# A change to a kernel

A Trainium2 kernel in Tile. Each change is traced through the code before it is run; then its result is given, and at the end why.

## The inputs

From the reference program:

~~~python
D_MODEL = 1024
BATCH = 1
SEQ = 512
DEPTH = 2
GRID_W = 64
CTX_LEN = 256
HEAD_DIM = 64
N_Q_HEADS = 8
N_KV_HEADS = 2
ATTN_WIDTH = N_Q_HEADS * HEAD_DIM
KV_WIDTH = 2 * N_KV_HEADS * HEAD_DIM
CONV_CH = D_MODEL - ATTN_WIDTH
CONF_K = 31
ROPE_AXIS_DIM = HEAD_DIM // 2
ROPE_THETA = 10000.0
Q_BLOCK = 128
EVEN_IN = ATTN_WIDTH + KV_WIDTH + 2 * CONV_CH
SC_K = 3
N_EXPERTS = 16
EC_CAPACITY = 2
EXPERT_FF = 1024
N_MOD = 6
EPS = 1e-6
N_EVEN = (DEPTH + 1) // 2
N_ODD = DEPTH // 2
kernel_name = "hybrid_attn_conformer_shortconv_ec_moe_dit"
_drawn_inputs = setup_inputs
def setup_inputs(seed: int = 0) -> dict:
    key = jax.random.key(seed)
    ks = iter(jax.random.split(key, 32))
    def nrm(shape, s):
        return jax.random.normal(next(ks), shape, jnp.float32) * s
    def gain(shape):
        return 1.0 + nrm(shape, 0.1)
    L, D, E, F = DEPTH, D_MODEL, N_EXPERTS, EXPERT_FF
    return {
        "x": nrm((BATCH, SEQ, D), 1.0),
        "c": nrm((BATCH, D), 1.0),
        "ctx": nrm((BATCH, CTX_LEN, D), 1.0),
        "c_ctx": nrm((D,), 1.0),
        "ada_w": nrm((L, D, N_MOD * D), 0.5 * D ** -0.5),
        "ada_b": nrm((L, N_MOD * D), 0.1),
        "norm1_g": gain((L, D)),
        "norm2_g": gain((L, D)),
        "ev_w_in": nrm((N_EVEN, D, EVEN_IN), D ** -0.5),
        "ev_q_g": gain((N_EVEN, HEAD_DIM)),
        "ev_k_g": gain((N_EVEN, HEAD_DIM)),
        "ev_conv_w": nrm((N_EVEN, CONF_K, CONV_CH), CONF_K ** -0.5),
        "ev_conv_b": nrm((N_EVEN, CONV_CH), 0.02),
        "ev_ln_g": gain((N_EVEN, CONV_CH)),
        "ev_ln_b": nrm((N_EVEN, CONV_CH), 0.02),
        "ev_w_out": nrm((N_EVEN, ATTN_WIDTH + CONV_CH, D), (ATTN_WIDTH + CONV_CH) ** -0.5),
        "sc_w_in": nrm((N_ODD, D, 3 * D), D ** -0.5),
        "sc_conv_w": nrm((N_ODD, SC_K, D), SC_K ** -0.5),
        "sc_w_out": nrm((N_ODD, D, D), D ** -0.5),
        "moe_w_r": nrm((L, D, E), D ** -0.5),
        "moe_w_gate": nrm((L, E, D, F), D ** -0.5),
        "moe_w_up": nrm((L, E, D, F), D ** -0.5),
        "moe_w_down": nrm((L, E, F, D), F ** -0.5),
        "final_g": gain((D,)),
    }
def setup_inputs(seed=0):
    import zlib
    import numpy as np
    out = dict(_drawn_inputs(seed))
    spreads = {}
    factors = {'ctx': 5.438,
     'ev_q_g': 8.0,
     'ev_k_g': 8.0,
     'ev_conv_b': 8.0,
     'ev_ln_g': 2.944,
     'ev_ln_b': 8.0}
    for name, (base, spread) in spreads.items():
        noise = np.random.default_rng([zlib.crc32(name.encode()), seed]).standard_normal(out[name].shape)
        drawn = base * np.exp(spread * noise) if base else spread * noise
        out[name] = jnp.asarray(drawn.astype(out[name].dtype))
    for name, factor in factors.items():
        out[name] = (out[name] * factor).astype(out[name].dtype)
    return out
~~~

## The kernel

This version passes the check below. Parts that the changes do not touch are left out, as marked.

~~~python
from contextlib import ExitStack
import concourse.bass as bass
import concourse.tile as tile
from concourse import mybir
from concourse.masks import make_identity
from concourse._compat import with_exitstack
F32 = mybir.dt.float32
F32R = mybir.dt.float32r
I32 = mybir.dt.int32
U32 = mybir.dt.uint32
AF = mybir.ActivationFunctionType
OP = mybir.AluOpType
AX = mybir.AxisListType
D = 1024
S = 512
KD = D // 128
NT = S // 128
NCTX = 2
NE = 16
EPS = 1e-6
TAPS = 31
PADW = 544
@with_exitstack
def backbone(ctx, tc, x, c, cx, c_ctx, ada_w, ada_b, norm1_g, norm2_g, ev_w_in, ev_q_g, ev_k_g,
             ev_conv_w, ev_conv_b, ev_ln_g, ev_ln_b, ev_w_out, sc_w_in, sc_conv_w, sc_w_out,
             moe_w_r, moe_w_gate, moe_w_up, moe_w_down, final_g, rope_cos, rope_sin, out):
    nc = tc.nc
    pe, act, dve, pool = nc.tensor, nc.scalar, nc.vector, nc.gpsimd
    ctx.enter_context(tc.manual_schedule())
    keep = ctx.enter_context(tc.tile_pool(name="keep", bufs=1))
    ringp = ctx.enter_context(tc.tile_pool(name="ringp", bufs=4))
    bigp = ctx.enter_context(tc.tile_pool(name="bigp", bufs=9))
    wp = ctx.enter_context(tc.tile_pool(name="wp", bufs=3))
    tp = ctx.enter_context(tc.tile_pool(name="tp", bufs=7))
    cp = ctx.enter_context(tc.tile_pool(name="cp", bufs=6))
    pp = ctx.enter_context(tc.tile_pool(name="pp", bufs=6))
    sp = ctx.enter_context(tc.tile_pool(name="sp", bufs=4))
    psum = ctx.enter_context(tc.tile_pool(name="psum", bufs=1, space=bass.MemoryType.PSUM))
    cnt = [0]
    def nm(p):
        cnt[0] += 1
        return f"{p}{cnt[0]}"
    def T(shape, dt=F32):
        return tp.tile(shape, dt, tag="t", name=nm("t"))
    def BIG(shape, dt=F32):
        return bigp.tile(shape, dt, tag="big", name=nm("big"))
    def W(shape, dt=F32):
        return wp.tile(shape, dt, tag="w", name=nm("w"))
    def P3(shape, dt=F32):
        return pp.tile(shape, dt, tag="p", name=nm("p"))
    def C4(shape, dt=F32):
        return cp.tile(shape, dt, tag="c", name=nm("c"))
    def RING(shape):
        return ringp.tile(shape, F32, tag="ring", name=nm("ring"))
    slots = [0]
    def SLOT(shape):
        slots[0] += 1
        i = (slots[0] - 1) % 14
        return RING(shape) if i < 4 else W(shape) if i < 7 else BIG(shape)
    def PA(shape):
        return psum.tile(shape, F32, tag="pa", name=nm("pa"), bufs=2)
    def PB(shape):
        return psum.tile(shape, F32, tag="pb", name=nm("pb"), bufs=4)
    def SM(shape, dt=F32, tag="sm", bufs=24):
        return sp.tile(shape, dt, tag=tag, name=nm("sm"), bufs=bufs)
    def K(shape, name, dt=F32):
        return keep.tile(shape, dt, tag=name, name=name)
    def bcast_rows(src, n):
        return bass.AP(tensor=src.tensor, offset=src.offset, ap=[[0, 128], [1, n]])
    hall = K([128, NT, D], "hall")
    h = [hall[:, t] for t in range(NT)]
    for t in range(NT):
        nc.sync.dma_start(h[t], x[0, t * 128:(t + 1) * 128, :])
    va = T([128, 128])
    act.dma_start(va[0:96], ada_b.rearrange("l (j p) -> (l j) p", p=128))
    act.dma_start(va[96:112], norm1_g.rearrange("l (j p) -> (l j) p", p=128))
# ... lines 77 to 86 left out
    qkg = K([128, 128], "qkg")
    pool.dma_start(qkg[:, 0:64], bcast_rows(ev_q_g, 64))
    pool.dma_start(qkg[:, 64:128], bcast_rows(ev_k_g, 64))
    cst = K([128, 2, NT, 32], "cst")
    pool.dma_start(cst[:, 0], rope_cos.rearrange("(t p) f -> p t f", p=128))
    pool.dma_start(cst[:, 1], rope_sin.rearrange("(t p) f -> p t f", p=128))
    wr = K([128, 2, KD, NE], "wr")
    for l in range(2):
        pool.dma_start(wr[:, l], moe_w_r[l].rearrange("(k p) e -> p k e", p=128))
    wra = K([128, KD, 32], "wra")
    pool.memset(wra, 0.0)
    ident = K([128, 128], "ident")
    make_identity(nc, ident)
    ones = K([128, 128], "ones")
    dve.memset(ones, 1.0)
    G5 = K([128, D], "G5")
    iota = K([128, S], "iota")
    pool.iota(iota, pattern=[[1, S]], base=0, channel_multiplier=0, allow_small_or_imprecise_dtypes=True)
    def vec_T(src, n, name):
        p = PB([128, 128])
        pe.transpose(p[:, 0:n], src[0:n, :], ident[0:n, 0:n])
        dst = K([128, n], name)
        dve.tensor_copy(dst, p[:, 0:n])
        return dst
# ... lines 111 to 118 left out
    def ada_finish(l, r, ps):
        st = T([128, 4, 128])
        act.copy(st, ps.rearrange("p (a b) -> p a b", b=128))
        pt = PB([128, 4, 4, 32])
        for cb in range(4):
            pe.transpose(pt[:, cb], st[:, cb, :], ident)
        for b in range(2 if l == 0 and r == 0 else 1):
            dve.tensor_tensor(
                mT[l][b][:, r * 16:(r + 1) * 16].rearrange("p (g a) -> p a g", a=4),
                pt[:, :, :, b],
                vaT[:, l * 48 + r * 16:l * 48 + (r + 1) * 16].rearrange("p (g a) -> p a g", a=4),
                op=OP.add)
    def ada_chunk(l, r, k):
        w = RING([128, 2048])
        nc.sync.dma_start(w, ada_w[l, k * 128:(k + 1) * 128, r * 2048:(r + 1) * 2048])
        return w
    def ada_vec_steps(l, rounds):
        for r in rounds:
            acc = [C4([128, 512]) for _ in range(4)]
            for k in range(KD):
                w = ada_chunk(l, r, k)
                for g in range(4):
                    wg = w[:, g * 512:(g + 1) * 512]
                    if k == 0:
                        dve.tensor_scalar(acc[g], wg, csil[:, k, 0:1], None, op0=OP.mult)
                    else:
                        dve.scalar_tensor_tensor(acc[g], wg, csil[:, k, 0:1], acc[g], op0=OP.mult, op1=OP.add)
                yield
            yield
            ps = PB([128, 512])
            for g in range(4):
                pe.matmul(ps[32 * g:32 * g + 32, :], ones[:, 0:32], acc[g], start=True, stop=True,
                          tile_position=(0, 32 * g))
            ada_finish(l, r, ps)
    def ada_steps(jobs, ahead):
        ws = {}
        ps = None
        for i, (l, r, k) in enumerate(jobs):
            for n in range(i, min(i + ahead + 1, len(jobs))):
                if n not in ws:
                    ws[n] = ada_chunk(*jobs[n])
            w = ws.pop(i)
            if k == 0:
                ps = PB([128, 512])
            for g in range(4):
                pe.matmul(ps[32 * g:32 * g + 32, :], csil[:, k, :], w[:, g * 512:(g + 1) * 512],
                          start=(k == 0), stop=(k == KD - 1), tile_position=(0, 32 * g))
            if k == KD - 1:
                ada_finish(l, r, ps)
            yield
    def mod_scale(l, b, g0, s0, name):
        a = K([128, KD], name)
        dve.scalar_tensor_tensor(a, mT[l][b][:, s0 * 8:s0 * 8 + 8], 1.0, vaT[:, g0:g0 + 8],
                                 op0=OP.add, op1=OP.mult)
        return a
    def row_bcast(col, dst):
        for half in range(2):
            p = PB([128, 4, 128])
            for j in range(4):
                dg = T([128, 128])
                dve.tensor_scalar(dg, ident, col[:, half * 4 + j:half * 4 + j + 1], None, op0=OP.mult)
                pe.matmul(p[:, j], ones, dg, start=True, stop=True)
            act.copy(dst[half], p.rearrange("p a b -> p (a b)"))
    def gate_rows(l):
        G2 = [C4([128, 512]) for _ in range(2)]
        row_bcast(mT[l][0][:, 16:24], G2)
        return G2
    def router_setup(l):
        a2 = mod_scale(l, 0, 112 + l * 8, 4, f"a2_{l}")
        sh2 = mT[l][0][:, 24:32]
        for k in range(KD):
            pool.tensor_scalar(wra[:, k, 0:NE], wr[:, l, k], a2[:, k:k + 1], None, op0=OP.mult)
        pc = PB([128, NE])
        for k in range(KD):
            pe.matmul(pc, sh2[:, k:k + 1].to_broadcast([128, 128]), wr[:, l, k], start=(k == 0), stop=(k == KD - 1))
        cb = SM([128, NE])
        dve.tensor_copy(cb, pc)
        return a2, sh2, cb
    def newton(v, ss, inv, n):
        dve.tensor_scalar(v, ss, inv, EPS, op0=OP.mult, op1=OP.add)
        ii = SM([128, n], I32, tag=f"nt{n}", bufs=4)
        dve.tensor_scalar(ii, v.bitcast(I32), 1, None, op0=OP.logical_shift_right)
        y = SM([128, n], tag=f"nt{n}", bufs=4)
        dve.tensor_scalar(y.bitcast(I32), ii, -1.0, float(0x5F3759DF), op0=OP.mult, op1=OP.add)
        dve.tensor_scalar(v, v, -0.5, None, op0=OP.mult)
        t = SM([128, n], tag=f"nt{n}", bufs=4)
        for _ in range(3):
            dve.tensor_tensor(t, y, y, op=OP.mult)
            dve.tensor_tensor(t, t, v, op=OP.mult)
            dve.scalar_tensor_tensor(y, t, 1.5, y, op0=OP.add, op1=OP.mult)
        return y
    def rms_rstd(tiles):
        n = len(tiles)
        ss = SM([128, n])
        for i, a in enumerate(tiles):
            junk = PA([128, D])
            act.activation(junk, a, AF.Square, accum_out=ss[:, i:i + 1])
        v = SM([128, n], tag=f"nt{n}", bufs=4)
        return newton(v, ss, 1.0 / D, n)
    def normalise(tiles, dst):
        rstd = rms_rstd(tiles)
        for i, a in enumerate(tiles):
            dve.tensor_scalar(dst[i], a, rstd[:, i:i + 1], None, op0=OP.mult)
    def split(hi, lo, src):
        act.copy(hi, src)
        pool.tensor_tensor(lo, src, hi.bitcast(F32), op=OP.subtract)
    def norm_T(xr, n, a, sh, hi, lo, hook=None, ks=range(KD), lag=2):
        w = n * 128
        for k in ks:
# ... lines 228 to 236 left out
        if hook:
            for k in range(KD - lag, KD):
                hook(k)
    def mm3(o, terms, first=True, last=True):
        n = len(terms)
        for i, (ah, al, bh, bl) in enumerate(terms):
            pe.matmul(o, ah, bh, start=first and i == 0, stop=False)
            pe.matmul(o, ah, bl, start=False, stop=False)
            pe.matmul(o, al, bh, start=False, stop=last and i == n - 1)
    def load_piece(src, c0, slot=None):
        w = (slot or RING)([128, KD, 256])
        nc.sync.dma_start(w, src[:, c0:c0 + 256].rearrange("(k p) n -> p k n", p=128))
        return w
    def split_cols(w, j):
        hl = W([128, 2, KD, 128], F32R)
        split(hl[:, 0], hl[:, 1], w[:, :, j * 128:(j + 1) * 128])
        return hl[:, 0], hl[:, 1]
    def split_rows(w, kh):
        hl = W([128, 2, 4, 256], F32R)
        split(hl[:, 0], hl[:, 1], w[:, kh * 4:(kh + 1) * 4, :])
        return hl[:, 0], hl[:, 1]
    def run_units(units, ahead=2, done=None):
        done = done or {}
        for i in range(min(ahead, len(units))):
            if i not in done:
                done[i] = units[i][0]()
        for i, (_, run) in enumerate(units):
            if i + ahead < len(units):
                done[i + ahead] = units[i + ahead][0]()
            run(done.pop(i))
    def chan_mm(p, w, Hh, Hl, mid=None):
        for kh in range(2):
            mm3(p, [(w[0][:, k], w[1][:, k], Hh[k], Hl[k]) for k in range(kh * 4, kh * 4 + 4)],
                first=(kh == 0), last=(kh == 1))
            if kh == 0 and mid:
                mid()
    def tok_mm(p, w, kh, Zh, Zl, n, mid=None):
        for t in range(n):
            ts_ = slice(t * 128, (t + 1) * 128)
            mm3(p[:, t], [(Zh[kh * 4 + k][:, ts_], Zl[kh * 4 + k][:, ts_], w[0][:, k], w[1][:, k])
                          for k in range(4)], first=(kh == 0 and t % 2 == 0), last=(kh == 1 and t % 2 == 1))
# ... lines 278 to 280 left out
    for _ in ada_steps([(0, 0, k) for k in range(KD)], 0):
        pass
    adas = ada_steps([(0, r, k) for r in (1, 2) for k in range(KD)] + [(1, 0, k) for k in range(KD)], 2)
    def fill(n):
        for _ in range(n):
            next(adas, None)
# ... lines 287 to 294 left out
    hnh = [BIG([128, 4, S], F32R) for _ in range(2)]
    hnl = [BIG([128, 4, S], F32R) for _ in range(2)]
    Hh = [hnh[k // 4][:, k % 4] for k in range(KD)]
    Hl = [hnl[k // 4][:, k % 4] for k in range(KD)]
    raws = {"u0": pu0, "g0": pg0}
    first = {}
    def first_mm(p, w):
        def f(k):
            mm3(p, [(w[0][:, k], w[1][:, k], Hh[k], Hl[k])], first=(k == 0), last=(k == KD - 1))
        return f
# ... lines 305 to 309 left out
    def conv_steps():
        for j in range(4):
            while gpads[j] is None:
                yield
            pair = [C4([128, S]), C4([128, S])]
            gp = gpads[j]
            accs[j] = pair[0]
            dve.tensor_scalar(pair[0], gp[:, 0:S], vcT[:, j:j + 1], vbT[:, j:j + 1], op0=OP.mult, op1=OP.add)
            dve.tensor_scalar(pair[1], gp[:, 1:1 + S], vcT[:, 4 + j:5 + j], None, op0=OP.mult)
            yield
            for k in range(2, TAPS):
                acc = pair[k % 2]
                dve.scalar_tensor_tensor(acc, gp[:, k:k + S], vcT[:, k * 4 + j:k * 4 + j + 1], acc,
                                         op0=OP.mult, op1=OP.add)
                yield
            dve.tensor_tensor(pair[0], pair[0], pair[1], op=OP.add)
            yield
    conv = conv_steps()
    def taps(n):
        for _ in range(n):
            next(conv, None)
    qt = BIG([128, NT, 512])
    kvt = BIG([128, NT + NCTX, 256])
    ck = {}
    def need(name, c0):
        def f():
            raws[name] = load_piece(win, c0)
        return f
    def glu_units(j):
        def run_u(w):
            if j == 0:
                ck["u"] = first_p
                return
            ck["u"] = PB([128, S])
            chan_mm(ck["u"], w, Hh, Hl)
        def run_g(w):
            psg = PB([128, S])
            chan_mm(psg, w, Hh, Hl)
            sg = T([128, S])
            act.activation(sg, psg, AF.Sigmoid)
            gp = gpads[j] = C4([128, PADW])
            pool.memset(gp[:, 0:15], 0.0)
            pool.memset(gp[:, 15 + S:PADW], 0.0)
            dve.tensor_tensor(gp[:, 15:15 + S], ck["u"], sg, op=OP.mult)
        return [(lambda: split_cols(raws[f"u{j // 2}"], j % 2), run_u),
                (lambda: split_cols(raws[f"g{j // 2}"], j % 2), run_g)]
    def ctx_prep():
        xc = BIG([128, 2, D])
        xc1 = [xc[:, t] for t in range(NCTX)]
        normalise(hch, xc1)
        ck["h"] = BIG([128, KD, 256], F32R)
        ck["l"] = BIG([128, KD, 256], F32R)
        def flip_ctx(k):
            norm_T(xc1, NCTX, ac, mT[0][1][:, 0:8], lambda k: ck["h"][:, k], lambda k: ck["l"][:, k], ks=[k])
        return [lambda k=k: flip_ctx(k) for k in range(KD)]
    def kv_unit(kh):
        def run(w):
            if kh == 0:
                ck["p"] = PA([128, NT, 256])
                ck["c"] = PA([128, NCTX, 256])
            tok_mm(ck["p"], w, kh, Hh, Hl, NT)
            tok_mm(ck["c"], w, kh, [ck["h"][:, k] for k in range(KD)], [ck["l"][:, k] for k in range(KD)], NCTX)
            if kh == 1:
                act.copy(kvt[:, 0:NT], ck["p"])
                act.copy(kvt[:, NT:NT + NCTX], ck["c"])
        return (lambda: split_rows(raws["kv"], kh), run)
    def q_unit(i, kh):
        def run(w):
            if kh == 0:
                ck["p"] = PA([128, NT, 256])
            tok_mm(ck["p"], w, kh, Hh, Hl, NT)
            if kh == 1:
                act.copy(qt[:, :, i * 256:(i + 1) * 256], ck["p"])
        return (lambda: split_rows(raws[f"q{i}"], kh), run)
    rs = {}
    def head_rstd(tag, srcs, nhead):
        n = len(srcs) * nhead
        ss = SM([128, n], tag=f"ss{tag}", bufs=1)
        for t, a in enumerate(srcs):
            sq = T([128, nhead, 64])
            act.activation(sq, a.rearrange("p (a b) -> p a b", b=64), AF.Square)
            dve.tensor_reduce(ss[:, t * nhead:(t + 1) * nhead], sq, axis=AX.X, op=OP.add)
        vv = SM([128, n], tag=f"nt{tag}", bufs=1)
        rs[tag] = SM([128, n], tag=f"rs{tag}", bufs=1)
        dve.tensor_copy(rs[tag], newton(vv, ss, 1.0 / 64, n))
    def k_stats():
        head_rstd("k", [kvt[:, t, 0:128] for t in range(NT + NCTX)], 2)
    def q_stats(half):
        head_rstd(f"q{half}", [qt[:, t, half * 256:(half + 1) * 256] for t in range(NT)], 4)
    tabs = []
    def rope_tables():
        for i in range(2):
            tb = G5[:, i * 512:(i + 1) * 512].rearrange("p (a b c) -> p a b c", a=4, b=NT)
            g1 = qkg[:, i * 64:i * 64 + 32]
            g2 = qkg[:, i * 64 + 32:i * 64 + 64]
            for n_, (cs, g) in enumerate(((0, g1), (1, g2), (0, g2), (1, g1))):
                pool.tensor_tensor(tb[:, n_], cst[:, cs], g[:, None, :].to_broadcast([128, NT, 32]), op=OP.mult)
            tabs.append(tb)
    def rope(x1, x2, tb, u, d1, d2):
        pool.tensor_tensor(u[0], x1, tb[0], op=OP.mult)
        pool.tensor_tensor(u[1], x2, tb[1], op=OP.mult)
        pool.tensor_tensor(u[2], x2, tb[2], op=OP.mult)
        pool.tensor_tensor(u[3], x1, tb[3], op=OP.mult)
        pool.tensor_tensor(d1, u[0], u[1], op=OP.subtract)
        pool.tensor_tensor(d2, u[2], u[3], op=OP.add)
    KT = [BIG([128, 2, NT * 128 + NCTX * 128], F32R) for _ in range(2)]
    QT = [BIG([128, 4, S], F32R) for _ in range(2)]
    NK = NT + NCTX
    def k_prep():
        kn = P3([128, NK, 2, 64])
        dve.tensor_tensor(kn, kvt[:, :, 0:128].rearrange("p t (a b) -> p t a b", b=64),
                          rs["k"].rearrange("p (t a) -> p t a", a=2)[:, :, :, None].to_broadcast([128, NK, 2, 64]),
                          op=OP.mult)
        kr = P3([128, NK, 2, 64])
        dve.tensor_tensor(kr[:, NT:].rearrange("p t a b -> p (t a) b"), kn[:, NT:].rearrange("p t a b -> p (t a) b"),
                          qkg[:, 64:128][:, None, :].to_broadcast([128, 2 * NCTX, 64]), op=OP.mult)
        for a in range(2):
            u = T([128, 4, NT, 32])
            rope(kn[:, 0:NT, a, 0:32], kn[:, 0:NT, a, 32:64], [tabs[1][:, i] for i in range(4)],
                 [u[:, i] for i in range(4)], kr[:, 0:NT, a, 0:32], kr[:, 0:NT, a, 32:64])
        def halves_k(t):
            k2 = T([128, 2, 2, 2, 64], F32R)
            src = kr[:, t][:, :, None, :].to_broadcast([128, 2, 2, 64])
            dve.tensor_copy(k2[:, :, 0], src)
            dve.tensor_tensor(k2[:, :, 1], src, k2[:, :, 0].bitcast(F32), op=OP.subtract)
            return lambda: flip_k(t, k2)
        def flip_k(t, k2):
            p = PB([128, 2, 2, 128])
            for kv in range(2):
                for i in range(2):
                    pe.transpose(p[:, kv, i], k2[:, kv, i].bitcast(F32).rearrange("p a b -> p (a b)"), ident)
            for kv in range(2):
                act.copy(KT[kv][:, :, t * 128:(t + 1) * 128], p[:, kv])
        return [lambda t=t: halves_k(t) for t in range(NK)]
    def q_prep(t, half):
        hs = slice(half * 4, half * 4 + 4)
        qq = P3([128, 2, 4, 64])
        qn, qr = qq[:, 0], qq[:, 1]
        dve.tensor_tensor(qn, qt[:, t].rearrange("p (a b) -> p a b", b=64)[:, hs],
                          rs[f"q{half}"][:, t * 4:t * 4 + 4][:, :, None].to_broadcast([128, 4, 64]), op=OP.mult)
        u = T([128, 4, 4, 32])
        rope(qn[:, :, 0:32], qn[:, :, 32:64], [tabs[0][:, i, t][:, None, :].to_broadcast([128, 4, 32]) for i in range(4)],
             [u[:, i] for i in range(4)], qr[:, :, 0:32], qr[:, :, 32:64])
        def halves_q():
            q2 = T([128, 4, 2, 64], F32R)
            dve.tensor_copy(q2[:, :, 0], qr)
            dve.tensor_tensor(q2[:, :, 1], qr, q2[:, :, 0].bitcast(F32), op=OP.subtract)
            return lambda: flip_q(q2)
        def flip_q(q2):
            p = PB([128, 4, 128])
            for i in range(4):
                pe.transpose(p[:, i], q2[:, i].bitcast(F32).rearrange("p a b -> p (a b)"), ident)
            act.copy(QT[half][:, :, t * 128:(t + 1) * 128], p)
        return halves_q
    units = (glu_units(0) + glu_units(1) + [kv_unit(0), kv_unit(1), q_unit(0, 0), q_unit(0, 1)] + glu_units(2)
             + [q_unit(1, 0), q_unit(1, 1)] + glu_units(3))
    later = []
    def advance(limit=None):
        todo = later[:limit]
        del later[:len(todo)]
        new = []
        for f in todo:
            g = f()
            if g:
                new += g if isinstance(g, list) else [g]
        later.extend(new)
    hooks = {0: [need("kv", 512), ctx_prep], 1: [need("q0", 0), rope_tables], 3: [need("u1", 1024)],
             4: [need("g1", 1536)], 5: [k_stats, k_prep], 6: [need("q1", 256)],
             7: [lambda: q_stats(0), lambda: q_prep(0, 0), lambda: q_prep(1, 0)],
             8: [lambda: q_prep(2, 0), lambda: q_prep(3, 0)],
             11: [lambda: q_stats(1)], 12: [lambda: q_prep(0, 1), lambda: q_prep(1, 1)]}
    def wrap(i, u):
        def run(w):
            fill(1)
            u[1](w)
            advance(4)
            for f in hooks.get(i, []):
                g = f()
                if g:
                    later.extend(g if isinstance(g, list) else [g])
            taps(9 if i < 12 else 5)
        return (u[0], run)
    run_units([wrap(i, u) for i, u in enumerate(units)], done=first)
    mh = BIG([128, 4, S], F32R)
    ml = BIG([128, 4, S], F32R)
    gh = BIG([128, 4, S], F32R)
    gl = BIG([128, 4, S], F32R)
    def ln_steps():
        pm = PB([128, S])
        for j in range(4):
            pe.matmul(pm, ones, accs[j], start=(j == 0), stop=(j == 3))
        yield
        pv = None
        for j in range(4):
            dve.scalar_tensor_tensor(accs[j], pm, -1.0 / S, accs[j], op0=OP.mult, op1=OP.add)
            if j % 2:
                yield
        pv = PB([128, S])
        for j in range(4):
            sq = T([128, S])
            act.activation(sq, accs[j], AF.Square)
            pe.matmul(pv, ones, sq, start=(j == 0), stop=(j == 3))
            if j % 2:
                yield
        vv, yy, t2 = (T([128, S]) for _ in range(3))
        dve.tensor_scalar(vv, pv, 1.0 / S, EPS, op0=OP.mult, op1=OP.add)
        dve.tensor_scalar(t2.bitcast(I32), vv.bitcast(I32), 1, None, op0=OP.logical_shift_right)
        yield
        dve.tensor_scalar(yy.bitcast(I32), t2.bitcast(I32), -1.0, float(0x5F3759DF), op0=OP.mult, op1=OP.add)
        dve.tensor_scalar(vv, vv, -0.5, None, op0=OP.mult)
        yield
        for _ in range(3):
            dve.tensor_tensor(t2, yy, yy, op=OP.mult)
            yield
            dve.tensor_tensor(t2, t2, vv, op=OP.mult)
            dve.scalar_tensor_tensor(yy, t2, 1.5, yy, op0=OP.add, op1=OP.mult)
            yield
        for j in range(4):
            dve.tensor_tensor(accs[j], accs[j], yy, op=OP.mult)
            yield
        yield "tail"
        for j in range(4):
            act.activation(accs[j], accs[j], AF.Silu, scale=vbT[:, 4 + j:5 + j], bias=vbT[:, 8 + j:9 + j])
            act.copy(gh[:, j], accs[j])
            dve.tensor_tensor(gl[:, j], accs[j], gh[:, j].bitcast(F32), op=OP.subtract)
    ln = ln_steps()
    steps = [(pr, t, hh) for pr in range(4) for t in range(NT) for hh in (2 * pr, 2 * pr + 1)]
    st = {}
    sums = {}
    def score(i):
        pr, t, hh = steps[i]
        ts_ = slice(t * 128, (t + 1) * 128)
        if i % 8 == 0:
            sums[pr] = SM([128, 8], tag="sums", bufs=2)
        s_ = PA([128, 2, 512])
        sf = s_.rearrange("p a b -> p (a b)")[:, 0:NK * 128]
        for b0, b1 in ((0, 512), (512, NK * 128)):
            for n_ in range(2):
                pe.matmul(sf[:, b0:b1], QT[hh // 4][:, hh % 4, ts_], KT[pr // 2][:, n_, b0:b1],
                          start=(n_ == 0), stop=(n_ == 1))
        st_ = SM([128, 2], bufs=8, tag="soft")
        dve.tensor_reduce(st_[:, 0:1], sf, axis=AX.X, op=OP.max)
        dve.tensor_scalar(st_[:, 1:2], st_[:, 0:1], -0.125, None, op0=OP.mult)
        st[i] = (sf, st_)
    def expo(i):
        pr = steps[i][0]
        sf, st_ = st[i]
        p_ = P3([128, NK * 128])
        act.activation(p_, sf, AF.Exp, scale=0.125, bias=st_[:, 1:2], accum_out=sums[pr][:, i % 8:i % 8 + 1])
        st[i] = [p_, None]
    def flip(i):
        p_ = st[i][0]
        pt = P3([128, NK, 128])
        p1 = PB([128, 4, 128])
        for kt in range(4):
            pe.transpose(p1[:, kt], p_[:, kt * 128:(kt + 1) * 128], ident)
        act.copy(pt[:, 0:4], p1)
        p2 = PB([128, 2, 128])
        for kt in range(2):
            pe.transpose(p2[:, kt], p_[:, (4 + kt) * 128:(5 + kt) * 128], ident)
        act.copy(pt[:, 4:6], p2)
        st[i][1] = pt
    pos = {}
    def apply_v(i):
        pr, t, hh = steps[i]
        kv = pr // 2
        if t == 0:
            pos[pr] = PB([128, S])
        po = pos[pr]
        ts_ = slice(t * 128, (t + 1) * 128)
        for kt in range(NK):
            for n_ in range(2):
                pe.matmul(po[64 * n_:64 * n_ + 64, ts_], kvt[:, kt, 128 + kv * 64:192 + kv * 64],
                          st[i - 1 + n_][1][:, kt], start=(kt == 0), stop=(kt == NK - 1),
                          tile_position=(0, 64 * n_))
        if t == NT - 1:
            rinv = SM([128, 8], tag="rinv", bufs=2)
            dve.reciprocal(rinv, sums[pr])
            rw = T([128, NT, 2, 64])
            dve.tensor_copy(rw, rinv.rearrange("p (q a) -> p q a", a=2)[:, :, :, None].to_broadcast([128, NT, 2, 64]))
            rr = PB([128, S])
            for q in range(NT):
                pe.matmul(rr[:, q * 128:(q + 1) * 128], rw[:, q].rearrange("p a b -> p (a b)"), ident,
                          start=True, stop=True)
            rb = T([128, S])
            act.copy(rb, rr)
            o = T([128, S])
            dve.tensor_tensor(o, po, rb, op=OP.mult)
            act.copy(mh[:, pr], o)
            dve.tensor_tensor(ml[:, pr], o, mh[:, pr].bitcast(F32), op=OP.subtract)
    ns = len(steps)
    wout = {}
    score(0)
    score(1)
    fill(2)
    expo(0)
    tail = False
    for i in range(ns):
        if i + 1 < ns:
            expo(i + 1)
        if i + 2 < ns:
            score(i + 2)
        flip(i)
        if i and i % 2 == 0:
            apply_v(i - 1)
        advance(1)
        if i % 2 and i < 12:
            fill(1)
        if i in (3, 5):
            later.append(q_prep(i // 2 + 1, 1))
        if i < 14:
            taps(2)
        if i == 14:
            taps(124)
        if i >= 14 and not tail:
            tail = next(ln) == "tail"
        if i == 20:
            wout["G2"] = gate_rows(0)
        if i == 21:
            wout["r"] = router_setup(0)
        if i == 24:
            wout[0] = load_piece(ev_w_out[0], 0)
            wout[1] = load_piece(ev_w_out[0], 256)
            wout["s"] = {n_: split_rows(wout[n_], 0) for n_ in range(2)}
    apply_v(ns - 1)
    fill(48)
    for _ in ln:
        pass
    def out_proj(l, wout, zh, zl, ow, G2, before=(), done=None):
        ssp = SM([128, 4, NT], tag="ssp", bufs=1)
        pa = {}
        ps = {}
        def unit(i, kh):
            def prep():
                if i not in ow:
                    ow[i] = load_piece(wout, i * 256)
                return split_rows(ow[i], kh)
            def run(w):
                cs = slice(i * 256, (i + 1) * 256)
                if kh == 0:
                    pa[i] = PA([128, NT, 256])
                tok_mm(pa[i], w, kh, zh, zl, NT)
                for f, j in after.get((i, kh), ()):
                    f(j)
                if kh == 0:
                    return
                o = [T([128, 2, 256]) for _ in range(2)]
                for th in range(2):
                    dve.tensor_tensor(o[th], pa[i][:, 2 * th:2 * th + 2],
                                      G2()[i // 2][:, (i % 2) * 256:(i % 2) * 256 + 256][:, None, :].to_broadcast([128, 2, 256]), op=OP.mult)
                    dve.tensor_tensor(hall[:, 2 * th:2 * th + 2, cs], hall[:, 2 * th:2 * th + 2, cs], o[th],
                                      op=OP.add)
                    for t in (2 * th, 2 * th + 1):
                        act.activation(o[th][:, t % 2], h[t][:, cs], AF.Square, accum_out=ssp[:, i, t:t + 1])
            return prep, run
        hT = {}
        def logits_flip(i):
            for k in (2 * i, 2 * i + 1):
                p = PB([128, S])
                for t in range(NT):
                    pe.transpose(p[:, t * 128:(t + 1) * 128], h[t][:, k * 128:(k + 1) * 128], ident)
                hT[k] = T([128, S])
                (act.copy if k % 2 else dve.tensor_copy)(hT[k], p)
        def logits_mm(i):
            if i == 0:
                ps["l"] = PB([128, 128])
            pl = ps["l"]
            for k in (2 * i, 2 * i + 1):
                for t in range(NT):
                    pe.matmul(pl[32 * t:32 * t + 32, :], wra[:, k], hT[k][:, t * 128:(t + 1) * 128],
                              start=(k == 0), stop=(k == KD - 1), tile_position=(0, 32 * t))
        after = {(1, 1): [(logits_flip, 0)], (2, 0): [(logits_mm, 0), (logits_flip, 1)], (3, 0): [(logits_mm, 1)],
                 (3, 1): [(logits_flip, 2)]}
# ... lines 683 to 686 left out
        return ssp, ps["l"]
    zh = [mh[:, k] for k in range(4)] + [gh[:, k] for k in range(4)]
    zl = [ml[:, k] for k in range(4)] + [gl[:, k] for k in range(4)]
    route0 = out_proj(0, ev_w_out[0], zh, zl, {0: wout[0], 1: wout[1]}, lambda: wout["G2"],
                      done=wout["s"])
    def moe(l, setup, route):
        a2, sh2, cb = setup
        ssp, pl = route
        lg = T([128, 128])
        act.copy(lg, pl)
        pt = PB([128, NT, 32])
        pe.transpose(pt.rearrange("p a b -> p (a b)"), lg, ident)
        ss = SM([128, NT])
        dve.tensor_reduce(ss, ssp.rearrange("p a b -> p b a"), axis=AX.X, op=OP.add)
        rstd = newton(SM([128, NT], tag="nt4", bufs=4), ss, 1.0 / D, NT)
        lt = SM([128, NT, NE], tag="af", bufs=2)
        dve.tensor_tensor(lt, pt[:, :, 0:NE], rstd[:, :, None].to_broadcast([128, NT, NE]), op=OP.mult)
        dve.tensor_tensor(lt, lt, cb[:, None, :].to_broadcast([128, NT, NE]), op=OP.add)
        mx = SM([128, NT])
        dve.tensor_reduce(mx, lt, axis=AX.X, op=OP.max)
        af = SM([128, NT, NE], tag="af", bufs=2)
        dve.tensor_tensor(af, lt, mx[:, :, None].to_broadcast([128, NT, NE]), op=OP.subtract)
        act.activation(af, af, AF.Exp)
        sm = SM([128, NT])
        dve.tensor_reduce(sm, af, axis=AX.X, op=OP.add)
        rc = SM([128, NT])
        dve.reciprocal(rc, sm)
        dve.tensor_tensor(af, af, rc[:, :, None].to_broadcast([128, NT, NE]), op=OP.mult)
        pq = PB([128, S])
        for t in range(NT):
            pe.transpose(pq[0:NE, t * 128:(t + 1) * 128], af[:, t], ident)
        work = [T([128, S]) for _ in range(2)]
        dve.tensor_copy(work[0][0:NE], pq[0:NE])
        xr = [BIG([128, 2, D]) for _ in range(2)]
        xr2 = [xr[t // 2][:, t % 2] for t in range(NT)]
        for t in range(NT):
            act.activation(xr2[t], h[t], AF.Copy, scale=rstd[:, t:t + 1])
        gd = SM([128, 128], tag="gd", bufs=2)
        ix = SM([128, 64], U32, tag="ix", bufs=1)
        idd = SM([128, 128], tag="gd", bufs=2)
        for r in range(8):
            g8 = gd[0:NE, r * 8:(r + 1) * 8]
            src, dst = work[r % 2][0:NE], work[1 - r % 2][0:NE]
            dve.max(out=g8, in_=src)
            if r < 7:
                dve.match_replace(out=dst, in_to_replace=g8, in_values=src, imm_value=-1.0)
# ... lines 733 to 736 left out
        pg = PB([128, 2, NE])
        pe.transpose(pg[:, 0], gd[0:NE], ident[0:NE, 0:NE])
        pe.transpose(pg[:, 1], idd[0:NE], ident[0:NE, 0:NE])
        gateT = SM([128, NE], tag="gateT", bufs=1)
        dve.tensor_copy(gateT, pg[:, 0])
        isel = SM([128, NE // 2], tag="isel", bufs=1)
        pgi = pg[:, 1].rearrange("p (a b) -> p a b", b=2)
        dve.tensor_copy(isel[0:64], pgi[0:64, :, 0])
        dve.tensor_copy(isel[64:128], pgi[64:128, :, 1])
        def gather(pair):
            C = P3([128, S])
            dve.tensor_scalar(C, iota, isel[:, pair:pair + 1], None, op0=OP.is_equal)
            pp_ = PB([128, NT, 128])
            for t in range(NT):
                pe.transpose(pp_[:, t], C[:, t * 128:(t + 1) * 128], ident)
            Pm = T([128, NT, 128])
            act.copy(Pm, pp_)
            pa = PA([128, KD, 128])
            xs = [C4([128, 4, 128]) for _ in range(2)]
            def part(ks):
                for k in ks:
                    for t in range(NT):
                        pe.matmul(pa[:, k], xr2[t][:, k * 128:(k + 1) * 128], Pm[:, t],
                                  start=(t == 0), stop=(t == NT - 1))
                for k in ks:
                    dve.tensor_scalar(xs[k // 4][:, k % 4], pa[:, k], a2[:, k:k + 1], sh2[:, k:k + 1],
                                      op0=OP.mult, op1=OP.add)
            return C, xs, part
        def scatter(C, ys):
            for t in range(NT):
                for dh in range(2):
                    ds = slice(dh * 512, (dh + 1) * 512)
                    p = PB([128, 512])
                    pe.matmul(p, C[:, t * 128:(t + 1) * 128], ys[dh], start=True, stop=True)
                    dve.tensor_tensor(h[t][:, ds], h[t][:, ds], p, op=OP.add)
        def chunks(src, e):
            for kk in range(0, KD, 2):
                w = SLOT([128, 2, D])
                nc.sync.dma_start(w, src[l, e, kk * 128:(kk + 2) * 128, :].rearrange("(k p) n -> p k n", p=128))
                for k in (kk, kk + 1):
                    yield k, w[:, k - kk]
        def halves(ps, lhs, w, k):
            for f in range(2):
                pe.matmul(ps[64 * f:64 * f + 64, :], lhs, w[:, f * 512:(f + 1) * 512], start=(k == 0),
                          stop=(k == KD - 1), tile_position=(0, 64 * f))
# ... lines 782 to 846 left out
        def __init__(self, buf):
            self.buf = buf
        def __getitem__(self, k):
            return self.buf[k // 4][:, k % 4]
    zh, zl = Z(zhb), Z(zlb)
    def sc_unit(j, i):
        def prep():
            if j % 2 == 0 and j:
                praw[i] = load_piece(sc_w_in[0], (D, 2 * D, 0)[i] + (j // 2) * 256)
            return split_cols(praw[i], j % 2)
# ... lines 857 to 895 left out
    rstd = rms_rstd(h)
# ... lines 897 to 900 left out
_INS = ['x', 'c', 'ctx', 'c_ctx', 'ada_w', 'ada_b', 'norm1_g', 'norm2_g', 'ev_w_in', 'ev_q_g', 'ev_k_g',
        'ev_conv_w', 'ev_conv_b', 'ev_ln_g', 'ev_ln_b', 'ev_w_out', 'sc_w_in', 'sc_conv_w', 'sc_w_out',
        'moe_w_r', 'moe_w_gate', 'moe_w_up', 'moe_w_down', 'final_g', 'rope_cos', 'rope_sin']
_OUTS = [((1, 512, 1024), 'float32')]
def _rope_tables():
    import numpy as _np
    f = _np.float32
    pos = _np.arange(S)
    row, col = (pos // 64).astype(f), (pos % 64).astype(f)
    inv = _np.power(f(10000.0), -_np.arange(0, 32, 2).astype(f) / f(32)).astype(f)
    ang = _np.concatenate([row[:, None] * inv, col[:, None] * inv], axis=-1).astype(f)
    return _np.cos(ang).astype(f), _np.sin(ang).astype(f)
def kernel(**inputs):
# ... lines 914 to 921 left out
    arrays, args = {}, []
    for name in _INS:
        a = _np.ascontiguousarray(inputs[name])
        arrays[f"in_{name}_dram"] = a
        args.append(nc.dram_tensor(f"in_{name}_dram", a.shape, _mybir.dt.from_np(a.dtype), kind="ExternalInput").ap())
    for i, (shape, dtype) in enumerate(_OUTS):
        dt = _mybir.dt.from_np(_np.dtype(dtype))
        args.append(nc.dram_tensor(f"out_{i}_dram", shape, dt, kind="ExternalOutput").ap())
# ... lines 930 to 935 left out
~~~

## The check

Each version is built for the chip and then run in the instruction-level simulator with its race detector on. The run must end, and the outputs must be finite and agree with the reference within bounds. A version can fail by a data race, a semaphore race, a deadlock, NaN or inf, wrong values, a read of memory that it has not written, or a refusal by the build. The simulator fills memory that was never written with NaN and refuses most reads of bytes that still belong to an earlier tile. Tile gives a tile its slot at its first write; tiles of one tag take their slots in the order in which the code first writes them, while other ready work may be reordered; a deadlock over slots is found when the kernel is built.

## Change 1, to the kernel above

~~~diff
--- before.py
+++ after.py
@@ -31,9 +31,8 @@
     ringp = ctx.enter_context(tc.tile_pool(name="ringp", bufs=4))
     bigp = ctx.enter_context(tc.tile_pool(name="bigp", bufs=9))
     wp = ctx.enter_context(tc.tile_pool(name="wp", bufs=3))
-    tp = ctx.enter_context(tc.tile_pool(name="tp", bufs=7))
-    cp = ctx.enter_context(tc.tile_pool(name="cp", bufs=6))
-    pp = ctx.enter_context(tc.tile_pool(name="pp", bufs=6))
+    tp = ctx.enter_context(tc.tile_pool(name="tp", bufs=11))
+    pp = ctx.enter_context(tc.tile_pool(name="pp", bufs=5))
     sp = ctx.enter_context(tc.tile_pool(name="sp", bufs=4))
     psum = ctx.enter_context(tc.tile_pool(name="psum", bufs=1, space=bass.MemoryType.PSUM))
     cnt = [0]
@@ -49,7 +48,7 @@
     def P3(shape, dt=F32):
         return pp.tile(shape, dt, tag="p", name=nm("p"))
     def C4(shape, dt=F32):
-        return cp.tile(shape, dt, tag="c", name=nm("c"))
+        return tp.tile(shape, dt, tag="t", name=nm("t"))
     def RING(shape):
         return ringp.tile(shape, F32, tag="ring", name=nm("ring"))
     slots = [0]
@@ -412,7 +411,9 @@
         pool.tensor_tensor(u[3], x1, tb[3], op=OP.mult)
         pool.tensor_tensor(d1, u[0], u[1], op=OP.subtract)
         pool.tensor_tensor(d2, u[2], u[3], op=OP.add)
-    KT = [BIG([128, 2, NT * 128 + NCTX * 128], F32R) for _ in range(2)]
+    KA = BIG([128, 2, (NT + NCTX) * 128], F32R)
+    KB = BIG([128, 2, (NT + NCTX) * 128], F32R)
+    dve.tensor_copy(KB[64:96], ones[64:96, 0:1][:, :, None].to_broadcast([32, 2, (NT + NCTX) * 128]))
     QT = [BIG([128, 4, S], F32R) for _ in range(2)]
     NK = NT + NCTX
     def k_prep():
@@ -438,8 +439,8 @@
             for kv in range(2):
                 for i in range(2):
                     pe.transpose(p[:, kv, i], k2[:, kv, i].bitcast(F32).rearrange("p a b -> p (a b)"), ident)
-            for kv in range(2):
-                act.copy(KT[kv][:, :, t * 128:(t + 1) * 128], p[:, kv])
+            act.copy(KA[:, :, t * 128:(t + 1) * 128], p[:, :, 0])
+            act.copy(KB[0:64, :, t * 128:(t + 1) * 128], p[0:64, :, 1])
         return [lambda t=t: halves_k(t) for t in range(NK)]
     def q_prep(t, half):
         hs = slice(half * 4, half * 4 + 4)
@@ -504,26 +505,22 @@
             dve.scalar_tensor_tensor(accs[j], pm, -1.0 / S, accs[j], op0=OP.mult, op1=OP.add)
             if j % 2:
                 yield
-        pv = PB([128, S])
+        pv = PB([128, NT])
         for j in range(4):
             sq = T([128, S])
             act.activation(sq, accs[j], AF.Square)
-            pe.matmul(pv, ones, sq, start=(j == 0), stop=(j == 3))
-            if j % 2:
-                yield
-        vv, yy, t2 = (T([128, S]) for _ in range(3))
-        dve.tensor_scalar(vv, pv, 1.0 / S, EPS, op0=OP.mult, op1=OP.add)
-        dve.tensor_scalar(t2.bitcast(I32), vv.bitcast(I32), 1, None, op0=OP.logical_shift_right)
+            for t in range(NT):
+                pe.matmul(pv[:, t:t + 1], sq[:, t * 128:(t + 1) * 128], ones[:, 0:1], start=(j == 0 and t == 0),
+                          stop=(j == 3 and t == 3))
+            yield
+        rstd = newton(SM([128, NT], tag="nt4", bufs=4), pv, 1.0 / S, NT)
         yield
-        dve.tensor_scalar(yy.bitcast(I32), t2.bitcast(I32), -1.0, float(0x5F3759DF), op0=OP.mult, op1=OP.add)
-        dve.tensor_scalar(vv, vv, -0.5, None, op0=OP.mult)
+        yy = PB([128, S])
+        for t in range(NT):
+            dg = T([128, 128])
+            dve.tensor_scalar(dg, ident, rstd[:, t:t + 1], None, op0=OP.mult)
+            pe.matmul(yy[:, t * 128:(t + 1) * 128], ones, dg, start=True, stop=True)
         yield
-        for _ in range(3):
-            dve.tensor_tensor(t2, yy, yy, op=OP.mult)
-            yield
-            dve.tensor_tensor(t2, t2, vv, op=OP.mult)
-            dve.scalar_tensor_tensor(yy, t2, 1.5, yy, op0=OP.add, op1=OP.mult)
-            yield
         for j in range(4):
             dve.tensor_tensor(accs[j], accs[j], yy, op=OP.mult)
             yield
@@ -533,105 +530,122 @@
             act.copy(gh[:, j], accs[j])
             dve.tensor_tensor(gl[:, j], accs[j], gh[:, j].bitcast(F32), op=OP.subtract)
     ln = ln_steps()
-    steps = [(pr, t, hh) for pr in range(4) for t in range(NT) for hh in (2 * pr, 2 * pr + 1)]
-    st = {}
-    sums = {}
-    def score(i):
-        pr, t, hh = steps[i]
+    NP = 4
+    mm = [K([128, NT, 32], f"mm{i}") for i in range(2)]
+    for m_ in mm:
+        pool.memset(m_, 0.0)
+    msk = K([128, 2], "msk")
+    pool.memset(msk, 0.0)
+    pool.memset(msk[64:68, 1:2], 1.0)
+    pool.memset(msk[64:66, 1:2], 0.0)
+    pool.memset(msk[64:66, 0:1], 1.0)
+    mx, sb, qb, pts, pos, acc = {}, {}, {}, {}, {}, {}
+    def score(pr, n_, t):
+        hh = 2 * pr + n_
+        g = hh // 4
         ts_ = slice(t * 128, (t + 1) * 128)
-        if i % 8 == 0:
-            sums[pr] = SM([128, 8], tag="sums", bufs=2)
-        s_ = PA([128, 2, 512])
-        sf = s_.rearrange("p a b -> p (a b)")[:, 0:NK * 128]
-        for b0, b1 in ((0, 512), (512, NK * 128)):
-            for n_ in range(2):
-                pe.matmul(sf[:, b0:b1], QT[hh // 4][:, hh % 4, ts_], KT[pr // 2][:, n_, b0:b1],
-                          start=(n_ == 0), stop=(n_ == 1))
-        st_ = SM([128, 2], bufs=8, tag="soft")
-        dve.tensor_reduce(st_[:, 0:1], sf, axis=AX.X, op=OP.max)
-        dve.tensor_scalar(st_[:, 1:2], st_[:, 0:1], -0.125, None, op0=OP.mult)
-        st[i] = (sf, st_)
-    def expo(i):
-        pr = steps[i][0]
-        sf, st_ = st[i]
-        p_ = P3([128, NK * 128])
-        act.activation(p_, sf, AF.Exp, scale=0.125, bias=st_[:, 1:2], accum_out=sums[pr][:, i % 8:i % 8 + 1])
-        st[i] = [p_, None]
-    def flip(i):
-        p_ = st[i][0]
-        pt = P3([128, NK, 128])
-        p1 = PB([128, 4, 128])
-        for kt in range(4):
-            pe.transpose(p1[:, kt], p_[:, kt * 128:(kt + 1) * 128], ident)
-        act.copy(pt[:, 0:4], p1)
-        p2 = PB([128, 2, 128])
-        for kt in range(2):
-            pe.transpose(p2[:, kt], p_[:, (4 + kt) * 128:(5 + kt) * 128], ident)
-        act.copy(pt[:, 4:6], p2)
-        st[i][1] = pt
-    pos = {}
-    def apply_v(i):
-        pr, t, hh = steps[i]
-        kv = pr // 2
+        if n_ == 0 and t == 0:
+            mx[pr] = SM([128, 2, 2, NT], bufs=2, tag="mx")
         if t == 0:
+            qb[hh] = T([128, S], F32R)
+            pool.tensor_copy(qb[hh][0:64], QT[g][0:64, hh % 4].bitcast(F32))
+        def mm2(o, ks_):
+            pe.matmul(o, QT[g][:, hh % 4, ts_], KA[:, g, ks_], start=True, stop=False)
+            pe.matmul(o, QT[g][0:64, hh % 4, ts_], KB[0:64, g, ks_], start=False, stop=True)
+        sa = PB([128, S])
+        mm2(sa, slice(0, S))
+        dve.tensor_reduce(mx[pr][:, n_, 0, t:t + 1], sa, axis=AX.X, op=OP.max)
+        if t % 2 == 0:
+            sb[hh] = PB([128, 2, 256])
+        mm2(sb[hh][:, t % 2], slice(S, NK * 128))
+        if t % 2:
+            dve.tensor_reduce(mx[pr][:, n_, 1, t - 1:t + 1], sb[hh], axis=AX.X, op=OP.max)
+    def max_rows(pr):
+        m_ = mm[pr % 2]
+        v = mx[pr]
+        dve.tensor_tensor(v[:, :, 0], v[:, :, 0], v[:, :, 1], op=OP.max)
+        hi = m_[:, :, 0:4].rearrange("p t (n w) -> p n w t", w=2)
+        dve.tensor_scalar(hi[:, :, 0].bitcast(F32R), v[:, :, 0], -1.0, None, op0=OP.mult)
+        dve.scalar_tensor_tensor(hi[:, :, 1].bitcast(F32R), v[:, :, 0], -1.0, hi[:, :, 0], op0=OP.mult,
+                                 op1=OP.subtract)
+        p = PB([128, S])
+        for t in range(NT):
+            pe.matmul(p[64:96, t * 128:(t + 1) * 128], m_[:, t], ident, start=True, stop=True, tile_position=(0, 64))
+        for n_ in range(2):
+            act.activation(qb[2 * pr + n_][64:96], p[64:96], AF.Copy, scale=msk[64:96, n_:n_ + 1])
+    def score_T(pr, kt):
+        g = pr // 2
+        ks_ = slice(kt * 128, (kt + 1) * 128)
+        p = PA([128, 2, S])
+        for n_ in range(2):
+            hh = 2 * pr + n_
+            pe.matmul(p[:, n_], KA[:, g, ks_], QT[g][:, hh % 4], start=True, stop=False)
+            pe.matmul(p[:, n_], KB[0:96, g, ks_], qb[hh][0:96], start=False, stop=True)
+        pts[pr, kt] = P3([128, 2, S])
+        act.activation(pts[pr, kt], p, AF.Exp, scale=0.125)
+    def apply_v(pr, kt):
+        g = pr // 2
+        if kt == 0:
             pos[pr] = PB([128, S])
+            acc[pr] = P3([128, 2, S])
         po = pos[pr]
-        ts_ = slice(t * 128, (t + 1) * 128)
-        for kt in range(NK):
-            for n_ in range(2):
-                pe.matmul(po[64 * n_:64 * n_ + 64, ts_], kvt[:, kt, 128 + kv * 64:192 + kv * 64],
-                          st[i - 1 + n_][1][:, kt], start=(kt == 0), stop=(kt == NK - 1),
-                          tile_position=(0, 64 * n_))
-        if t == NT - 1:
-            rinv = SM([128, 8], tag="rinv", bufs=2)
-            dve.reciprocal(rinv, sums[pr])
-            rw = T([128, NT, 2, 64])
-            dve.tensor_copy(rw, rinv.rearrange("p (q a) -> p q a", a=2)[:, :, :, None].to_broadcast([128, NT, 2, 64]))
-            rr = PB([128, S])
-            for q in range(NT):
-                pe.matmul(rr[:, q * 128:(q + 1) * 128], rw[:, q].rearrange("p a b -> p (a b)"), ident,
-                          start=True, stop=True)
-            rb = T([128, S])
-            act.copy(rb, rr)
-            o = T([128, S])
-            dve.tensor_tensor(o, po, rb, op=OP.mult)
-            act.copy(mh[:, pr], o)
-            dve.tensor_tensor(ml[:, pr], o, mh[:, pr].bitcast(F32), op=OP.subtract)
-    ns = len(steps)
+        pt = pts[pr, kt]
+        for n_ in range(2):
+            pe.matmul(po[64 * n_:64 * n_ + 64], kvt[:, kt, 128 + g * 64:192 + g * 64], pt[:, n_],
+                      start=(kt == 0), stop=(kt == NK - 1), tile_position=(0, 64 * n_))
+        if kt:
+            pool.tensor_tensor(acc[pr], pts[pr, 0] if kt == 1 else acc[pr], pt, op=OP.add)
+    def attn_out(pr):
+        rr = PB([128, S])
+        for n_ in range(2):
+            pe.matmul(rr[64 * n_:64 * n_ + 64], ones[:, 0:64], acc[pr][:, n_], start=True, stop=True,
+                      tile_position=(0, 64 * n_))
+        rb = T([128, S])
+        dve.reciprocal(rb, rr)
+        o = T([128, S])
+        dve.tensor_tensor(o, pos[pr], rb, op=OP.mult)
+        act.copy(mh[:, pr], o)
+        dve.tensor_tensor(ml[:, pr], o, mh[:, pr].bitcast(F32), op=OP.subtract)
+    NM = NP * NK
     wout = {}
-    score(0)
-    score(1)
-    fill(2)
-    expo(0)
-    tail = False
-    for i in range(ns):
-        if i + 1 < ns:
-            expo(i + 1)
-        if i + 2 < ns:
-            score(i + 2)
-        flip(i)
-        if i and i % 2 == 0:
-            apply_v(i - 1)
-        advance(1)
-        if i % 2 and i < 12:
+    plan = {}
+    def at(m, f, *args):
+        plan.setdefault(m, []).append((f, args))
+    for pr in range(NP):
+        for i, o_ in enumerate((-8, -7, -7, -6, -5, -5, -4, -3)):
+            at(pr * NK + o_, score, pr, i // 4, i % 4)
+        at(pr * NK - 2, max_rows, pr)
+        at(pr * NK + NK + 1, attn_out, pr)
+    def woven(m):
+        advance(2)
+        if m < 11:
+            taps(2)
             fill(1)
-        if i in (3, 5):
-            later.append(q_prep(i // 2 + 1, 1))
-        if i < 14:
-            taps(2)
-        if i == 14:
+        if m == 11:
             taps(124)
-        if i >= 14 and not tail:
-            tail = next(ln) == "tail"
-        if i == 20:
+        if m >= 11 and "tail" not in wout:
+            if next(ln) == "tail":
+                wout["tail"] = True
+        if m == 15:
             wout["G2"] = gate_rows(0)
-        if i == 21:
+        if m == 16:
             wout["r"] = router_setup(0)
-        if i == 24:
+        if m == 18:
             wout[0] = load_piece(ev_w_out[0], 0)
             wout[1] = load_piece(ev_w_out[0], 256)
             wout["s"] = {n_: split_rows(wout[n_], 0) for n_ in range(2)}
-    apply_v(ns - 1)
+    for m in range(-8, NM + 2):
+        if -1 <= m < NM - 1:
+            score_T((m + 1) // NK, (m + 1) % NK)
+        for f, args in plan.get(m, ()):
+            f(*args)
+        if m in (-4, -2):
+            later.append(q_prep(m // 2 + 4, 1))
+        if m < 0:
+            advance(1)
+        elif m < NM:
+            apply_v(m // NK, m % NK)
+            woven(m)
     fill(48)
     for _ in ln:
         pass
~~~

### Trace

1. Hunks in order.
- Pools: `tp` 7→11, `cp` removed, `pp` 6→5.
- `C4` now draws from tag `t`.
- `KT` becomes `KA`, `KB` (tag `big`); ones go into `KB[64:96]`.
- `flip_k` copies into `KA` and `KB[0:64]`.
- `ln_steps`: `pv` [128,4], `newton` on tag `nt4`, `yy` in `pb`.
- Attention rewritten: `mm`, `msk`, `mx`, `sb`, `qb` (t), `pts`/`acc` (p), `pos` (pb), a schedule over m=-8..25.

2. Space per partition. Old: 7×2048+6×2176+6×3072=45824. New: 11×2176+5×4096=44416. Added `mm` 1024, `msk` 32, `mx` 128; `soft`, `sums`, `rinv` go. The total shrinks.

3. Score terms. `p[:, kv, 0]` holds [khi;khi], `p[0:64, kv, 1]` holds klo, `QT` holds [qhi;qlo]. `mm2` gives qhi·khi+qlo·khi+qhi·klo; only the second-order lo·lo term is dropped. `g = hh // 4` equals `pr // 2`. Both matmuls start at row 0, so no second row tile writes the bank.

4. Is `mx` full before `max_rows`? `[n_,0,t]` is written for each t, `[n_,1,t-1:t+1]` at t=1,3 from `sb` [128,2,256]. The last score sits at 6pr-3, `max_rows` at 6pr-2. The `start=True` on `sb[:,1]` clears bits only, as the Trainium skill's "PSUM — Partial Sum Buffer" states; the group on `sb[:,0]` is already closed and its data stay.

5. Max rows. Column 2n+w of `m_` holds -max hi and lo of head n; columns 4..31 are zero from the memset. The matmul puts column j on partition 64+j, `tile_position=(0, 64)` matching `p[64:96]`. After its four memsets `msk` has column 0 = 1 on rows 64,65 and column 1 = 1 on rows 66,67. `KB[0:96]` times `qb[0:96]` adds klo·qhi − max. All 96 rows of both have writers (`pool.tensor_copy`, `act.activation`; `act.copy`, `dve.tensor_copy`); rows 96..127 are never read. The exponent peaks near 0, so each sum is about 1 or more and `reciprocal` is finite.

6. `apply_v`. The halves of `po` lie in quadrants 0-1 and 2-3, independent groups. `acc` = pts0+pts1 at kt=1, then kt=2..5: six terms, all in SBUF, legal on Pool. `rr` rows 64n.. carry head n's sums, matching `po`. `o` has the single PSUM input `pos[pr]`.

7. LayerNorm. `pv` has `start` only at j=0,t=0; columns 1..3 find clear bits and overwrite, later j accumulate. `ones`ᵀ·diag(rstd) spreads rstd along `yy`; `accs[j]*yy` has one PSUM input. `nt4` needs v, ii, y, t = 4 = bufs. Steps: m=11 `pm`, 12-13 centring, 14-17 `sq`, 18 `newton`, 19 `yy`, 20-23 scaling; `for _ in ln` runs the tail.

8. Is `QT[1]` ready? Unit 13 leaves two flips, run at m=-8,-7. `m // 2 + 4` gives t=2 at m=-4 (flip at -3) and t=3 at m=-2 (flip at -1). The first read is `score(2,0,0)` at m=4.

9. Tag `t`, 11 slots. Tap count: j0 and j1 finish by unit 7, j2 at unit 12, j3 has 5 steps after unit 13 and 27 of 31 after m=10. Until m=11 the convolution holds three `accs`, a pair and `gp`: 6. `qb[2pr]` is written at 6pr-8, `qb[2pr+1]` at 6pr-5, both last read at 6pr+4.
- Unit 7: four conv tiles plus six `k2` = 10.
- m=-2: 6+qb0..2+`u`+`q2` = 11 at most.
- m=1 (job 15 ends, `st`): 6+qb0..3+1 = 11.
- m=7: `attn_out(0)` precedes `score(2,1,0)` in `plan`: 6+qb2..4+`rb`+`o` = 11; qb5 then takes the slot of `rb`, whose reader was written earlier.
- m=9 (job 23, `st`): 6+qb2..5+1 = 11.
- m=15: 4 `accs`+qb4..7 = 8; `sq` is released, `G2[0]` 9, `dg` 10, `G2[1]` 11.
The count touches 11 and never needs a twelfth.

10. Tag `pb`, 4 slots. `pos[pr]` lives 6pr..6pr+7; the ada `ps` lives to m=1 and m=2..9.
- m=-2: ps, `p`, `sa`, `sb` = 4.
- m=1: ps, pos0, `sa`, `sb`; `pt` follows their reduces.
- m=6: pos0, ps, `sb`, `sa` = 4, then pos1 after the reduces.
- m=7: pos0, pos1, ps, `rr` = 4; then pos1, ps, `sa`, `sb`.
- m=12: pos1, `pm`, `sb`, `sa`; m=13: pos1, pos2, `pm`, `rr`.
- m=15: pos2, `pv`, `sb`, `sa`; then the `row_bcast` tiles.
- m=19: pos2, pos3, `rr`, then `yy`.
Each full moment is relieved by a reader that stands earlier in the code.

11. Tag `p`, 5 slots. At m=7: acc0, pts(1,0), pts(1,1), pts(1,2), then acc1 at its first write = 5; m=13 and 19 repeat it. At unit 8 four `qq` live, `kn` and `kr` already read. `pa` holds one two-bank tile per `score_T`, released by the Exp.

12. Tag `big`, 9 slots. `KB` now takes its slot before unit 0. Units 1-2: 4 hn+`KB`+`xc`+two `ck` = 8. Unit 5: `xc` out, `kvt` in, 8. Unit 9: 4+`KB`, `kvt`, `qt`, `KA`, `QT[0]` = 9. `QT[1]` at m=-8 follows the last hn read. At the end `KA`, `KB`, `kvt`, two `QT`, `mh`, `ml`, `gh`, `gl` = 9, `qt` last read at m=-2. The allocation of `hch` is in left-out lines.

13. Removed blocks held no explicit waits; Tile derives them from the accesses, including the rewrite of `mm[pr % 2]` and the overlapping `msk` memsets on Pool. The names `acc` and `mx` are locals in `conv_steps`, `ada_vec_steps` and `moe`, so the dicts survive. New F32R writes round on write from F32 sources; start partitions are 0 and 64. On a limit for a float32r matmul over 96 rows the Trainium skill does not say.

14. `out_proj` holds two `G2`, two `o` and up to four `hT`, within 11. The use of the `t` and `p` pools in the rest of `moe` and `sc_unit` is left out.

15. Weighing. No printed line gives a wrong value, an unwritten read or a slot cycle. The riskiest new access is the read of `qb[hh][0:96]` in `score_T`, closed by `act.activation(qb[2 * pr + n_][64:96], ...)` at 6pr-2, one step before `score_T(pr, 0)`. The tightest resource is tag `t` at exactly 11, closed at m=7 by the order in `plan`. The remaining risk is a slot deadlock in unseen code or a refused operand. The version is expected to pass.

Verdict before the run: it passes the check (chance of passing: 70 in 100).

### Result

The version passed the check.

## Why change 1 passed

A near version read memory that it had not written, or went out of bounds:

~~~text
RuntimeError: Attempt to read data for sbuf tensor big59_350 (id: 64) accessed memory that's potentially conflicting with
  - big34_242 (line 45, id: 48)
~~~

From that version to this one:

~~~diff
--- before.py
+++ after.py
@@ -622,6 +622,4 @@
             taps(2)
             fill(1)
-        if m in (2, 4):
-            later.append(q_prep(m // 2 + 1, 1))
         if m == 11:
             taps(124)
@@ -642,5 +640,9 @@
         for f, args in plan.get(m, ()):
             f(*args)
-        if 0 <= m < NM:
+        if m in (-4, -2):
+            later.append(q_prep(m // 2 + 4, 1))
+        if m < 0:
+            advance(1)
+        elif m < NM:
             apply_v(m // NK, m % NK)
             woven(m)
~~~

The fragile place is `QT[1]`. At `t == 0` the new `score` runs `pool.tensor_copy(qb[hh][0:64], QT[g][0:64, hh % 4].bitcast(F32))`, which reads all 512 columns. For `g` = 1 this first happens in `score(2, 0, 0)` at m = 12−8 = 4.

The rule comes from the code and the message. Every `flip_q` must stand before that read, because bytes not yet written under the tile's name still belong to the slot's earlier tile, and the read is refused.

`if m in (-4, -2)` with `if m < 0: advance(1)` keeps this order: the four `flip_q` calls run at m = −8, −7, −3 and −1.

The near version queued `q_prep` inside `woven` at m = 2 and 4, after `advance(2)`. The flip for t = 2 then came in `woven(4)`, behind that step's `score`, and the flip for t = 3 came at m = 6. Columns 256 to 511 had no writer at the copy. `big59_350` is likely `QT[1]`, and `big34_242` the earlier holder of its slot; the message names no variable.

The kernel before the change also queued these late, at `i in (3, 5)`. It was protected because it first read `QT[1]` for step 16, and only the slice `ts_`. Behaviour on a chip: not run.

The trace in hindsight. Step 8 decided it: flips at m = −8, −7, −3, −1, first read at m = 4. Step 15 ranked the `qb` read as riskiest, while the near version broke at `QT[1]`.

Step 12 is false in "Unit 9: … `QT[0]` = 9": unit 9 runs the four `halves_q`, so `QT[0]` is first written at unit 10. The count of 9 holds there.

The job numbers in steps 9 and 10 assumed no `fill` in left-out lines; steps 12 and 14 rested on left-out lines too. The pass settles the slot doubts for `t`, `p`, `pb` and `big`, and the build's acceptance of the 96-row float32r matmul.

To carry over. When a change widens a read from one slice to the whole tile, or moves it earlier in a hand-woven schedule, run the deferred queue by hand. Confirm that every slice's writer stands before the first read in the code.
